# A change to a kernel

A Trainium2 kernel in raw Bass. Each change is traced through the code before it is run; then its result is given, and at the end why.

## The inputs

From the reference program:

~~~python
D_MODEL = 2048
BATCH = 1
SEQ = 256
DEPTH = 2
D_MIX = D_MODEL
EPS = 1e-6
SWA_HEAD_DIM = 64
SWA_HEADS = D_MIX // 2 // SWA_HEAD_DIM
SWA_KV_HEADS = 4
SWA_GROUP = SWA_HEADS // SWA_KV_HEADS
SWA_WIDTH = SWA_HEADS * SWA_HEAD_DIM
SWA_KV_WIDTH = SWA_KV_HEADS * SWA_HEAD_DIM
WINDOW = 128
ROT_DIM = SWA_HEAD_DIM // 4
ROPE_THETA = 500000.0
SG_WIDTH = D_MIX // 4
SG_GROUPS = 8
SG_GROUP_DIM = SG_WIDTH // SG_GROUPS
SG_CHUNK = 128
GLA_HEADS = 4
GLA_WIDTH = D_MIX // 4
GLA_DV = GLA_WIDTH // GLA_HEADS
GLA_DK = GLA_DV // 2
GLA_KEY_WIDTH = GLA_HEADS * GLA_DK
GLA_GATE_RANK = 16
GLA_GATE_TAU = 16.0
GLA_CHUNK = 64
IN_SIZES = (SWA_WIDTH, SWA_KV_WIDTH, SWA_KV_WIDTH,
            SG_WIDTH, SG_WIDTH,
            GLA_KEY_WIDTH, GLA_KEY_WIDTH, GLA_WIDTH,
            GLA_GATE_RANK,
            D_MIX)
IN_PROJ_WIDTH = SWA_WIDTH + 2 * SWA_KV_WIDTH + 2 * SG_WIDTH + 2 * GLA_KEY_WIDTH + GLA_WIDTH + GLA_GATE_RANK + D_MIX
HEAD_DIM = 128
N_HEADS_A = 12
def setup_inputs(seed=0):
    out = dict(first_inputs(seed))
    for name, value in second_inputs(seed + 1).items():
        if name != "x":
            out[name + "_2"] = value
    return out
def setup_inputs(seed=0):
    import zlib
    import numpy as np
    out = dict(_drawn_inputs(seed))
    spreads = {}
    factors = {'b_mod': 3.039,
     'g_post': 2.669,
     'swa_sinks': 8.0,
     'sg_b': 2.745,
     'sg_ln_g': 7.812,
     'sg_ln_b': 32.957,
     'gla_b_gate': 3.918,
     'gla_norm_g': 3.744,
     'b_forget_2': 64.0,
     'b_gate_2': 59.376,
     'w_up_a_2': 5.097,
     'w_up_b_2': 2.948}
    for name, (base, spread) in spreads.items():
        noise = np.random.default_rng([zlib.crc32(name.encode()), seed]).standard_normal(out[name].shape)
        drawn = base * np.exp(spread * noise) if base else spread * noise
        out[name] = __import__('jax').numpy.asarray(drawn.astype(out[name].dtype))
    for name, factor in factors.items():
        out[name] = (out[name] * factor).astype(out[name].dtype)
    return out
~~~

## The kernel

This version passes the check below. Parts that the changes do not touch are left out, as marked.

~~~python
from contextlib import ExitStack
import numpy as np
import concourse.bass as bass
from concourse import mybir
F32 = mybir.dt.float32
F32R = mybir.dt.float32r
U32 = mybir.dt.uint32
I32 = mybir.dt.int32
ACT = mybir.ActivationFunctionType
ALU = mybir.AluOpType
AX = mybir.AxisListType
P = 128
SEQ = 256
TB = SEQ // P
D = 2048
KT = D // P
CW = 512
NCW = D // CW
GK = 2
SLOTS = 4
LINE = 128
NEG = -1.0e30
DEPTH = 2
# ... lines 24 to 26 left out
HPG = CW // HD
NGRP = 2 * NH2 // HPG
KT_UP = W2 // P
ALPHA = float((2 * DEPTH) ** 0.25)
# ... lines 31 to 43 left out
    for kind, _ in chunks:
# ... lines 45 to 91 left out
    raw, whi, wlo = rings
# ... lines 93 to 95 left out
    def sb(name, shape, dt=F32):
        return ctx.enter_context(nc.sbuf_tensor(name, shape, dt))
    def sem(name):
        return ctx.enter_context(nc.semaphore(name))
# ... lines 100 to 106 left out
    qT = sb("qT", [P, HPG, SEQ])
    kT = sb("kT", [P, HPG, SEQ])
# ... lines 109 to 134 left out
    eps = sb("eps", [P, 1])
    s_hi = sem("c_hi")
    s_lo = sem("c_lo")
    s_used = sem("c_used")
    s_acc = [sem(f"c_acc{i}") for i in range(2)]
    s_tfull = sem("c_tfull")
    s_thi = sem("c_thi")
    s_tfree = [sem(f"c_tfree{i}") for i in range(2)]
# ... lines 143 to 163 left out
    s_xn = sem("c_xn")
    s_xnp = sem("c_xnp")
    s_half = sem("c_half")
# ... lines 167 to 180 left out
    def multiplied(l, c):
        return s_used, at(l, GRAN2, SLOTS + FIRST2[c] + granules2(c))
    def acc_read(l, c):
        return s_acc[c % 2], at(l, nch // 2, c // 2 + 2)
# ... lines 185 to 188 left out
    def copied(l, name):
        return s_tfree[FILL2[name] % 2], at(l, NF2 // 2, FILL2[name] // 2 + 2)
    def filled(l, name):
        return s_tfull, at(l, NF2, FILL2[name] + 1)
    def bank_t(name):
        return psT[FILL2[name] % 2]
# ... lines 195 to 208 left out
        for i, (tb, start, width) in enumerate(PIECES):
# ... lines 210 to 237 left out
            def hi(n, l=l):
                act.wait_ge(s_w[n % SLOTS], at(l, 16 * GRAN2 // SLOTS, 16 * (n // SLOTS + 1)))
                act.wait_ge(s_used, at(l, GRAN2, n + 1))
                act.activation(whi[:, n % SLOTS, :], raw[:, n % SLOTS, :], ACT.Copy).then_inc(s_hi, 1)
# ... lines 242 to 334 left out
            def link(ins):
                links[0] += 1
                ins.then_inc(s_self, 1)
                dve.wait_ge(s_self, links[0])
            def lo(n, l=l):
                dve.wait_ge(s_hi, at(l, GRAN2, n + 1))
                dve.tensor_tensor(wlo[:, n % SLOTS, :], raw[:, n % SLOTS, :], whi[:, n % SLOTS, :].bitcast(F32),
                                  ALU.subtract).then_inc(s_lo, 1)
# ... lines 343 to 371 left out
            def gained(start, width, l):
                cols = slice(start, start + width)
                dve.wait_ge(s_xs, at(l, TB, TB))
                link(dve.tensor_tensor(x[:, :, cols], x[:, :, cols],
                                       gb[:, 0, cols].unsqueeze(1).broadcast_to([P, TB, width]), ALU.mult))
                return dve.tensor_tensor(x[:, :, cols], x[:, :, cols],
                                         gb[:, 1, cols].unsqueeze(1).broadcast_to([P, TB, width]), ALU.add)
# ... lines 379 to 567 left out
            def fill(name):
                i = FILL2[name]
                pe.wait_ge(s_tfree[i % 2], at(l, NF2 // 2, i // 2 + 1))
                kind, bank = name[0], bank_t(name)
                if kind in "xyaqk":
                    if kind == "x":
                        if name[1] < 2 * NV2:
                            pe.wait_ge(s_xn, at(l, 2 * NV2, name[1] + 1))
                        else:
                            pe.wait_ge(s_xnp, at(l, 2 * (NCW - NV2), name[1] - 2 * NV2 + 1))
                        src, col = x, 2 * P * name[1]
                    elif kind == "y":
                        pe.wait_ge(s_y, at(l, NCW, name[1] // 2 + 1))
                        src, col = y, 2 * P * name[1]
                    elif kind == "a":
                        pe.wait_ge(s_att, at(l, TB * NGRP, TB * (name[1] + 1)))
                        src, col = z, 2 * P * name[2]
                    else:
                        if name[1] < 3:
                            pe.wait_ge(s_rope, at(l, NGRP, 2 * name[1] + 1 + (kind == "k")))
                        else:
                            pe.wait_ge(*acc_read(l, group_chunk(name[1]) + (kind == "k")))
                        src, col = stage, 2 * P * name[2]
                    if name in (("x", 0), ("x", 1)):
                        for k in range(4):
                            t = pe.transpose(bank[:, k * P:(k + 1) * P], x[:, name[1], k * P:(k + 1) * P], ident[:])
                    else:
                        for k in range(2):
                            for tb in range(TB):
                                t = pe.transpose(bank[:, k * SEQ + tb * P:k * SEQ + (tb + 1) * P],
                                                 src[:, tb, col + k * P:col + (k + 1) * P], ident[:])
                else:
                    pe.wait_ge(s_exp, at(l, 3 * NGRP, 3 * name[1] + name[2] + 1))
                    for k in range(4):
                        t = pe.transpose(bank[:, k * P:(k + 1) * P], prob[:, name[2], k * P:(k + 1) * P], ident[:])
                t.then_inc(s_tfull, 1)
# ... lines 604 to 636 left out
            def accumulate(c, g, order):
                ahead, alow = (ahi, alo) if CHUNKS2[c][0] == "u" else (xhi, xlo)
                products = ((ahead, whi), (alow, whi), (ahead, wlo))
                n = FIRST2[c] + g
                for q, k, tb in order:
                    a, b = products[q]
                    kk = GK * g + k
                    m = pe.matmul(acc[c % 2][:, tb, :], a[:, kk, tb * P:(tb + 1) * P],
                                  b[:, n % SLOTS, k * CW:(k + 1) * CW], start=(kk == 0 and q == 0),
                                  stop=(kk == GK * granules2(c) - 1 and q == 2))
                return m
# ... lines 648 to 651 left out
            def one_row(c, g, tb):
                n = FIRST2[c] + g
                if tb == 0:
                    high(n)
                accumulate(c, g, [(q, k, tb) for q in (0, 1) for k in range(GK)])
                if tb == 0:
                    low(n)
                return accumulate(c, g, [(2, k, tb) for k in range(GK)])
            def leading():
                fill(("x", 0))
                if l == 0:
                    fill(("x", 1))
                pe.wait_ge(*copied(l, ("x", 0)))
                pe.wait_ge(s_acc[0], at(l, nch // 2, 1))
                for g in range(LEAD):
                    one_row(0, g, 0)
                    if g == 0 and l:
                        fill(("x", 1))
                pe.wait_ge(*copied(l, ("x", 1)))
                for g in range(LEAD):
                    one_row(0, g, 1).then_inc(s_used, 1)
                    if g == 0:
                        fill(("x", 2))
            def closing():
                c = nch - 1
                last = range(granules2(c) - CLOSING[l], granules2(c))
                for tb in range(TB):
                    for g in last:
                        m = one_row(c, g, tb)
                        if tb == 1:
                            m.then_inc(s_used, 1)
                        elif g == last[-1]:
                            m.then_inc(s_half, 1)
# ... lines 685 to 732 left out
        for kind, j in CHUNKS2:
# ... lines 734 to 742 left out
A_HEADS = 16
A_HD = 64
A_W = A_HEADS * A_HD
A_KV = 4
A_KVW = A_KV * A_HD
# ... lines 748 to 750 left out
S_W = D // 4
# ... lines 752 to 755 left out
G_DK = 64
G_KW = G_HEADS * G_DK
# ... lines 758 to 764 left out
CHUNKS1 = [("gqk", A_W + 2 * A_KVW + 2 * S_W), ("gv", A_W + 2 * A_KVW + 2 * S_W + 2 * G_KW), ("kv", A_W),
# ... lines 766 to 769 left out
GPC = KT // GK
NCH1 = len(CHUNKS1) + NCW
GRAN1 = NCH1 * GPC
R_OUT = len(CHUNKS1) * GPC
# ... lines 774 to 778 left out
AHEAD = SLOTS - 1
TOGETHER = (4, 3)
def place(l, r):
    n = TOGETHER[l]
    return (r % n, r // n) if r < n * GPC else divmod(r, GPC)
def done(l, c):
    return max(r for r in range(GRAN1) if place(l, r)[0] == c) + 1
EARLY = 2 * KT
LATE = [(0, 2, kt, half) for kt in range(KT) for half in range(2)]
LATE += [(1, third, kt, half) for kt in range(KT) for third in range(2) for half in range(2)]
LATE += [(1, 2, kt, half) for kt in range(KT) for half in range(2)]
# ... lines 790 to 795 stand in the diff
    steps += [(1, 21 + 2 * i) for i in range(32)]
    return {step: i for i, step in enumerate(steps)}
LATE_AT = late_steps()
assert sorted(LATE_AT.values()) == list(range(len(LATE)))
SCALED = [max(i for i, m in enumerate(LATE) if m[:2] == (1, 1) and m[2] == 2 * j + 1) for j in range(GPC)]
GATED = [max(i for i, m in enumerate(LATE) if m[:2] == (l, 2)) for l in range(DEPTH)]
# ... lines 802 to 819 left out
def ring_uses(item):
    if item in ITEM:
        return ITEM[item] // RING + 1 + (R_RING // SLOTS if ITEM[item] % RING < SLOTS else 0)
    return item[1] // SLOTS + 1
def h_fill(l, r):
    c, g = place(l, r)
# ... lines 826 to 836 stand in the diff
        out += [("ak", l, 0), ("ak", l, 1)]
    if r in (39, 46):
        out += [("aq", l, (r - 39) // 7, 0), ("aq", l, (r - 39) // 7, 1)]
    for grp, b in enumerate(R_SWA):
# ... lines 841 to 874 left out
FILL1 = {name: i for i, name in enumerate(n for s in STEPS1 for n in fills1(*s))}
UNIT1 = {name: i for i, name in enumerate(n for s in STEPS1 for n in units1(*s))}
def first_block(nc, ctx, x, rings, ps, dram, ident, s_next=None):
    raw, whi, wlo = rings
# ... lines 879 to 881 left out
    def sb(name, shape, dt=F32):
        return ctx.enter_context(nc.sbuf_tensor(name, shape, dt))
    def sem(name):
        return ctx.enter_context(nc.semaphore(name))
    hhi = sb("hhi", [P, KT, SEQ], F32R)
    hlo = sb("hlo", [P, KT, SEQ], F32R)
# ... lines 888 to 890 left out
    gain = sb("gain", [P, D])
    stage = sb("b_stage", [P, TB, CW])
    zt = sb("zt", [P, TB, CW])
    scr = sb("scr", [P, 6, CW])
    rt = sb("rt", [P, CW])
    av = sb("av", [P, TB, A_KVW])
    kT = sb("b_kT", [P, A_KV, SEQ])
    qT = sb("b_qT", [P, A_HEADS // 2, SEQ])
# ... lines 899 to 905 left out
    one = sb("b_one", [P, 1])
# ... lines 907 to 922 left out
    shift = sb("shift", [P, DEPTH, KT])
    scale = sb("scale", [P, DEPTH, KT])
# ... lines 925 to 933 left out
    sq = sb("sq", [P, TB, NCW])
    rms = sb("rms", [P, 2, TB])
    gsq = sb("gsq", [P, 2, TB, G_HEADS])
    stats = sb("b_stats", [P, TB, 6])
    mv = sb("b_mv", [P, TB, 2])
# ... lines 939 to 944 stand in the diff
    s_used = sem("b_used")
    s_acc = [sem(f"b_acc{i}") for i in range(2)]
    s_tfull = sem("b_tfull")
    s_thi = sem("b_thi")
    s_tfree = [sem(f"b_tfree{i}") for i in range(2)]
# ... lines 950 to 963 left out
    s_mcol = sem("b_mcol")
# ... lines 965 to 972 left out
    s_sq = sem("b_sq")
    s_half = sem("b_half")
    s_osq = sem("b_osq")
    s_ssum = sem("b_ssum")
    s_rms = sem("b_rms")
    s_xn = sem("b_xn")
    s_h = sem("b_h")
# ... lines 980 to 991 left out
    s_var = sem("b_var")
    s_std = sem("b_std")
# ... lines 994 to 999 stand in the diff
    lnr = sgl[:, 1, :].rearrange("p (a n) -> p a n", a=2)
    gv = gain[:, 0:TB * CW].rearrange("p (b n) -> p b n", b=TB)
    gqT, gkT = gain[:, TB * CW:(TB + 1) * CW], gain[:, (TB + 1) * CW:(TB + 2) * CW]
    kk = scr[:, 4:6, :]
    qq = [y[:, :, (2 + i) * CW:(3 + i) * CW] for i in range(2)]
    xT = [qT[:].rearrange("p h t -> p (h t)"), gain[:]]
    big = [mraw[:].rearrange("p a n -> p (a n)"), scr[:, 0:4, :].rearrange("p a n -> p (a n)"),
           sgl[:].rearrange("p a n -> p (a n)"), y[:, 0, :], y[:, 1, :]]
# ... lines 1008 to 1016 stand in the diff
    def chunk(l, name):
        return l * NCH1 + (len(CHUNKS1) + name if isinstance(name, int) else C1[name])
    def multiplied(c):
        l, k = divmod(c, NCH1)
        return s_used, GRAN1 * l + done(l, k)
    def split(n):
        return s_lo, n + 1
# ... lines 1024 to 1028 left out
    def bank_a(c):
        return quad[c % NCH1] if outside(c) else acc[turn(c) % 2]
    def acc_sem(c):
        return s_four[c % NCH1 - 2] if outside(c) else s_acc[turn(c) % 2]
    def acc_read(c):
        return acc_sem(c), c // NCH1 + 1 if outside(c) else turn(c) // 2 + 1
    def acc_free(c):
        return acc_sem(c), c // NCH1 if outside(c) else turn(c) // 2
# ... lines 1037 to 1042 left out
    def filled(name):
        return s_tfull, FILL1[name] + 1
    def copied(name):
        return s_tfree[FILL1[name] % 2], FILL1[name] // 2 + 1
    def bank_t(name):
        return psT[FILL1[name] % 2]
    def split_index(name):
        return GPC * (2 * name[1] + (name[0] == "y")) + name[2]
# ... lines 1051 to 1059 left out
        kind, i = item
# ... lines 1061 to 1082 left out
        for tb in range(TB):
# ... lines 1084 to 1143 left out
    def _(act):
        def hi(n):
            act.wait_ge(*landed(("w", n)))
            if n >= SLOTS:
                act.wait_ge(s_used, n - SLOTS + 1)
            act.activation(whi[:, n % SLOTS, :], slot(("w", n)), ACT.Copy).then_inc(s_hi, 1)
        def fill_copy(name, dst, rows=P, n=CW):
            act.wait_ge(*filled(name))
            act.activation(dst, bank_t(name)[0:rows, 0:n], ACT.Copy).then_inc(s_tfree[FILL1[name] % 2], 1)
        def fill_hi(name):
            if name[0] == "h":
                _, l, i = name
                if l == 0:
                    act.wait_ge(s_mcol, i + 1)
                else:
                    act.wait_ge(*filled(name))
                    act.wait_ge(s_mcol, GPC + i + 1)
                if i >= 2:
                    act.wait_ge(s_h, GPC * l + i - 1)
                src = zt[:, i % 2, :]
                for k in range(2):
                    kt, cols = 2 * i + k, slice(k * SEQ, (k + 1) * SEQ)
                    last = act.activation(src[:, cols], (bank_t(name) if l else xT_of(i))[:, cols], ACT.Identity,
                                          scale=scale[:, l, kt:kt + 1], bias=shift[:, l, kt:kt + 1])
                if l:
                    last.then_inc(s_tfree[FILL1[name] % 2], 1)
                else:
                    last.then_inc(s_aff, 1)
                act.wait_ge(*(copied(name) if l else (s_aff, i + 1)))
            else:
                act.wait_ge(*filled(name))
                act.wait_ge(s_used, GRAN1 * name[1] + R_OUT - GPC + y_tile(name[2]) // GK + 1)
# ... lines 1176 to 1223 stand in the diff
                    act.wait_ge(s_ang, 1)
                    act.activation(cs[:].rearrange("p a b n -> p (a b n)"),
                                   ang[:, 0:2].rearrange("p a b n -> p (a b n)"), ACT.Sin).then_inc(s_trig, 1)
                if R_OUT <= r < R_OUT + GPC:
                    fill_hi(("y", l, r - R_OUT))
                if r == R_CG - 5 + 4 * (1 - l):
                    act.wait_ge(s_par, 16 * n_par * (l + 1))
                    act.activation(wghi[:], wg[:], ACT.Copy).then_inc(s_wg, 1)
                if r == done(l, C1["gqk"]) + 3:
                    c = chunk(l, "gqk")
                    act.wait_ge(*multiplied(c))
                    act.activation(stage[:, :, 0:G_KW], bank_a(c)[:, :, 0:G_KW], ACT.Copy, scale=G_DK ** -0.5)
                    act.activation(stage[:, :, G_KW:], bank_a(c)[:, :, G_KW:], ACT.Copy).then_inc(acc_sem(c), 1)
# ... lines 1237 to 1290 left out
                for grp, b in enumerate(R_SWA):
                    if 5 <= r - b <= 7:
# ... lines 1293 to 1297 left out
                        for i in range(n):
                            p = act.activation(scr[:, u, i * w:(i + 1) * w], scr[:, u, i * w:(i + 1) * w], ACT.Exp,
                                               bias=mx[:, u, i:i + 1], accum_out=den[:, min(u, 1), h0 + i:h0 + i + 1])
# ... lines 1301 to 1317 left out
                if r in (R_GO + 3, R_GO + 4):
                    tb = r - R_GO - 3
                    act.wait_ge(*filled(("go", l, tb)))
                    act.activation(y[:, tb, 3 * CW:], bank_t(("go", l, tb))[:], ACT.Copy)\
                        .then_inc(s_tfree[FILL1["go", l, tb] % 2], 1)
# ... lines 1323 to 1326 left out
                if r in R_Z:
                    i = R_Z.index(r)
                    c = chunk(l, f"z{Z_ORDER[i]}")
                    act.wait_ge(*multiplied(c))
                    if i == 0:
                        act.wait_ge(*filled(("sg", l, 1)))
                    else:
# ... lines 1334 to 1348 stand in the diff
        def link(ins):
            links[0] += 1
            ins.then_inc(s_self, 1)
            dve.wait_ge(s_self, links[0])
        def lo(n):
            dve.wait_ge(s_hi, n + 1)
            dve.tensor_tensor(wlo[:, n % SLOTS, :], slot(("w", n)), whi[:, n % SLOTS, :].bitcast(F32),
                              ALU.subtract).then_inc(s_lo, 1)
        def fill_lo(name):
            dve.wait_ge(s_thi, split_index(name) + 1)
            if name[0] == "h":
                k, src = 2 * name[2], zt[:, name[2] % 2, :]
                signal = s_h
            else:
                k, src = y_tile(name[2]), bank_t(name)[:]
# ... lines 1364 to 1366 left out
        def tile(n):
            dve.wait_ge(s_m[n % len(big)], 16 * (n // len(big) + 1))
            kt, third = n // 2, 1 - n % 2
            dve.scalar_tensor_tensor(out=big[n % len(big)], in0=big[n % len(big)], scalar=1.0, in1=crow[:], op0=ALU.mult,
                                     op1=ALU.mult, accum_out=mcol[:, third, kt, 0:1]).then_inc(s_macc, 1)
        def late(i):
            _, third, kt, part = LATE[i]
            dve.wait_ge(*landed(("m", i)))
            dve.scalar_tensor_tensor(out=slot(("m", i)), in0=slot(("m", i)), scalar=1.0,
                                     in1=crow[:, part * MOD_W:(part + 1) * MOD_W], op0=ALU.mult, op1=ALU.mult,
                                     accum_out=mcol[:, third, kt, part:part + 1]).then_inc(s_macc, 1)
        def summed(third, kts):
            link(dve.tensor_tensor(mcol[:, third, kts, 0], mcol[:, third, kts, 0], mcol[:, third, kts, 1], ALU.add))
        def columns_of(l, j):
# ... lines 1381 to 1390 left out
            link(dve.scalar_tensor_tensor(out=scale[:, l, kts], in0=mcol[:, 1, kts, 0], scalar=1.0,
                                          in1=mbias[:, l, 1, kts], op0=ALU.add, op1=ALU.add))
            dve.tensor_tensor(scale[:, l, kts], scale[:, l, kts], gpre[:, l, kts], ALU.mult).then_inc(s_mcol, 1)
        def gate_columns(l):
            if l:
                dve.wait_ge(*copied(("gt", l - 1)))
            dve.wait_ge(s_macc, EARLY + GATED[l] + 1)
# ... lines 1398 to 1425 stand in the diff
            t1, t2 = v4[:, :, :, 0:half], v4[:, :, :, half:ROT]
            n = TB * heads * half
# ... lines 1428 to 1469 left out
        def angles():
# ... lines 1471 to 1489 left out
            dve.tensor_scalar(a, t, -1.0, float(np.pi / 2), ALU.mult, ALU.add).then_inc(s_ang, 1)
        dve.memset(ones[:], 1.0).then_inc(s_mem, 1)
        dve.memset(eps[:], EPS).then_inc(s_mem, 1)
# ... lines 1493 to 1510 stand in the diff
                        tile(n)
                    columns_of(0, r // 4)
# ... lines 1513 to 1519 stand in the diff
                if l == 0 and h_fill(l, r) is not None:
# ... lines 1521 to 1528 stand in the diff
                if r == R_CG + 6:
                    name = ("gl", l)
                    flat = la[:].rearrange("p b n -> p (b n)")
                    dve.wait_ge(*unit_full(name))
                    dve.tensor_tensor(la[:], bank_s(name)[:].rearrange("p (b n) -> p b n", b=TB),
                                      gbias[:].unsqueeze(1).broadcast_to([P, TB, G_KW]), ALU.add)\
# ... lines 1535 to 1537 left out
                    dve.tensor_tensor(zt[:, 0, :], zt[:, 0, :], flat, ALU.min).then_inc(s_neg, 1)
# ... lines 1539 to 1546 left out
                for i in range(-1, len(LEVELS)):
# ... lines 1548 to 1555 left out
                    if r == (R_LEVEL + 6 + 3 * i if i >= 0 else R_LEVEL + 1):
                        for odd in range(2):
# ... lines 1558 to 1560 left out
                            if i == 0:
                                dst = stx[:].rearrange("p (k o) t -> p k o t", o=2)[:, :, odd, :]
# ... lines 1563 to 1623 left out
                if r in (68, 69):
                    tb = r - 68
                    name = ("sg", l, tb)
                    dve.wait_ge(*filled(name))
                    dve.tensor_tensor(rt[:].rearrange("p (g e) -> p g e", e=S_GD),
                                      bank_t(name)[:].rearrange("p (g e) -> p g e", e=S_GD),
                                      sgb[:].unsqueeze(2).broadcast_to([P, S_G, S_GD]), ALU.add)\
                        .then_inc(s_tfree[FILL1[name] % 2], 1)
                    dve.wait_ge(*copied(name))
                    link(dve.tensor_tensor(y[:, tb, 2 * CW:3 * CW], y[:, tb, 2 * CW:3 * CW], rt[:], ALU.mult))
                if r - 1 in R_Z:
                    j = Z_ORDER[R_Z.index(r - 1)]
                    dve.wait_ge(*acc_read(chunk(l, f"z{j}")))
# ... lines 1637 to 1643 stand in the diff
                    if i in GATED:
# ... lines 1645 to 1661 stand in the diff
        pe.wait_ge(s_c, 16)
        for j in range(NCW):
            t = pe.matmul(quad[j // TB][:, j % TB, :], ones[0:1, :], crow[0:1, j * CW:(j + 1) * CW], start=True, stop=True)
        t.then_inc(s_crow, 1)
        pe.wait_ge(s_ident, 16)
        def fill(name):
            i, bank, kind, l = FILL1[name], bank_t(name), name[0], name[1]
            need(pe, (s_tfree[i % 2], i // 2))
            if kind == "x":
                for tb in range(TB):
                    pe.wait_ge(s_x[tb], 16)
                pe.wait_ge(s_xn, NCW)
                for k in range(2):
                    for tb in range(TB):
# ... lines 1676 to 1681 stand in the diff
                pe.wait_ge(s_xn, NCW * l + name[2] // 2 + 1)
                src, cols = y, [P * (2 * name[2] + k) for k in range(2)]
            elif kind == "y":
                pe.wait_ge(s_ym, NCW * l + name[2] // 2 + 1)
                src, cols = y, [P * (y_tile(name[2]) + k) for k in range(2)]
            elif kind in ("gq", "gk"):
                pe.wait_ge(*acc_read(chunk(l, "gqk")))
                src, cols = stage, [(kind == "gk") * G_KW + k * P for k in range(2)]
            elif kind == "ak":
                pe.wait_ge(s_rope, 3 * l + 1)
                src, cols = kk, [P * (2 * name[2] + k) for k in range(2)]
            elif kind == "gt":
                pe.wait_ge(s_gcol, l + 1)
                pe.transpose(bank[0:KT, 0:P], gcol[:], ident[:]).then_inc(s_tfull, 1)
                return
            elif kind == "aq":
                pe.wait_ge(s_rope, 3 * l + 2 + name[2])
                src, cols = qq[name[2]], [P * (2 * name[3] + k) for k in range(2)]
# ... lines 1700 to 1749 left out
        def unit(name):
# ... lines 1751 to 1763 left out
            elif kind == "sc":
# ... lines 1765 to 1780 left out
                for k, (kcol, qcol) in enumerate(spans):
                    for half, out in enumerate((bank, pair_bank)):
                        rows = slice(half * G_DK, (half + 1) * G_DK)
# ... lines 1784 to 1787 left out
            elif kind == "s":
                _, _, grp, tb, odd = name
# ... lines 1790 to 1792 left out
                if tb == 0:
                    if grp == 0:
                        for k in range(2):
                            pe.wait_ge(*copied(("ak", l, k)))
                    for k in range(2):
                        pe.wait_ge(*copied(("aq", l, grp // 2, k)))
                w = (tb + 1) * P
                for i in range(2):
                    for half, out in enumerate((bank, bank_s(("s", l, grp, tb, 1)))):
                        rows = slice(half * A_HD, (half + 1) * A_HD)
                        m = pe.matmul(out[:, i * w:(i + 1) * w], qT[rows, 2 * grp + i, tb * P:(tb + 1) * P],
                                      kT[rows, grp, 0:w], start=True, stop=True)
# ... lines 1805 to 1811 stand in the diff
            if (l, r) == (0, R_CG):
                for i in (2, 3):
                    pe.wait_ge(*acc_read(i))
            for name in fills1(l, r):
                fill(name)
            for name in units1(l, r):
                unit(name)
# ... lines 1819 to 1852 stand in the diff
    half = ROT // 2
    inv = np.float32(500000.0) ** (-(np.arange(half, dtype=np.float32) * np.float32(2.0 / ROT)))
    s, t = np.arange(P)[:, None], np.arange(P)[None, :]
# ... lines 1856 to 1860 left out
        after = (t // (2 * m)) * 2 * m + m
# ... lines 1862 to 1916 left out
def program(nc, dram):
    with ExitStack() as ctx:
        def sb(name, shape, dt=F32):
            return ctx.enter_context(nc.sbuf_tensor(name, shape, dt))
        sb("border", [P, LINE // 4 * 3])
        x = sb("x", [P, TB, D])
        ident = sb("ident", [P, P])
        rings = (sb("raw", [P, SLOTS, GK * CW]), sb("whi", [P, SLOTS, GK * CW], F32R),
                 sb("wlo", [P, SLOTS, GK * CW], F32R))
        acc = [ctx.enter_context(nc.psum_tensor(f"acc{i}", [P, TB, CW], F32)) for i in range(2)]
        psT = ctx.enter_context(nc.psum_tensor("psT", [P, TB, CW], F32))
        psS = ctx.enter_context(nc.psum_tensor("psS", [P, TB, CW], F32))
# ... lines 1929 to 1933 left out
def kernel(x, c, positions, w_mod, b_mod, g_pre, g_post, w_in, w_out, swa_sinks, sg_w, sg_b, sg_ln_g, sg_ln_b,
# ... lines 1935 to 1944 left out
    dram = {name: nc.dram_tensor(f"in_{name}", a.shape, mybir.dt.from_np(a.dtype), kind="ExternalInput").ap()
            for name, a in arrays.items()}
    dram["out"] = nc.dram_tensor("out_x", (SEQ, D), F32, kind="ExternalOutput").ap()
    dram["gate"] = nc.dram_tensor("gate_rows", (D,), F32).ap()
    dram["cum"] = nc.dram_tensor("cum_rows", (NH2, SEQ), F32).ap()
# ... lines 1950 to 1952 left out
~~~

## The check

Each version is built for the chip and then run in the instruction-level simulator with its race detector on. The run must end, and the outputs must be finite and agree with the reference within bounds. A version can fail by a data race, a semaphore race, a deadlock, NaN or inf, wrong values, a read of memory that it has not written, or a refusal by the build. The simulator fills memory that was never written with NaN and refuses most reads of bytes that still belong to an earlier tile. The race detector takes semaphore waits and drains, with what follows from them, as order. Queue order serves between TensorE's matmuls and transposes, except in the row-tile case below; on another engine it does not order a compute instruction's write after an earlier compute instruction's read, whatever the distance. It also counts as data races, when nothing orders them, two engines on one PSUM bank and 32-partition quadrant, reads included; two matmuls from different row tiles of one tiling mode into one bank and quadrant; and two Pool instructions in which different Q7 cores both read or both write the same 16 partitions, the cores being counted from each operand's start partition. A wait on an engine's compute instruction covers its earlier compute instructions. Most reads of SBUF or PSUM bytes last written under another tensor's name are refused, padding included.

## Change 1, to the kernel above

~~~diff
--- before.py
+++ after.py
@@ -790,6 +790,9 @@
 R_RING = TOGETHER[0] * GPC
 R_FULL = (62, 63, 64, 70, 71, 77, 99, 119)
 RING = SLOTS + 2
+CLOSE1 = 2
+LEAD1 = AHEAD
+QUARTER = GK * P
 def late_steps():
     steps = [(0, r) for r in range(R_RING, GRAN1) if r not in R_FULL]
     steps += [(1, 1 + i) for i in range(16)]
@@ -826,11 +829,11 @@
     return g if c == 0 else None
 def h_steps(l, r):
     n = TOGETHER[l]
-    return [r // n + 2] if l and r % n == 0 and r // n + 2 < GPC else []
+    return [r // n + 1] if l and r and r % n == 0 and r // n + 1 < GPC else []
 def fills1(l, r):
     if r < 0:
         return [("x", 0, i) for i in range(GPC)]
-    out = [("h", l, i) for i in ([0, 1] if l and r == 0 else []) + h_steps(l, r)]
+    out = [("hr", l, 0), ("hr", l, 1), ("h", l, 1)] if l and r == 0 else [("h", l, i) for i in h_steps(l, r)]
     if r == 34:
         out += [("gq", l), ("gk", l)]
     if r == 37:
@@ -939,6 +942,10 @@
     diag = sb("diag", [P, TB, P])
     lstd = sb("lstd", [P, 2, TB])
     eps = sb("b_eps", [P, 1])
+    cross = sb("cross", [P, TB, 2, NCW])
+    crosses = sb("crosses", [P, TB, 2])
+    ssq = sb("ssq", [P, TB])
+    rms_in = sb("rms_in", [P, 2, TB])
     s_w = [sem(f"b_w{i}") for i in range(RING)]
     s_hi = sem("b_hi")
     s_lo = sem("b_lo")
@@ -994,6 +1001,11 @@
     s_vn = sem("b_vn")
     s_ym = sem("b_ym")
     s_xd = sem("b_xd")
+    s_yq = sem("b_yq")
+    s_qsq = sem("b_qsq")
+    s_xa = sem("b_xa")
+    s_rhi = sem("b_rhi")
+    s_rlo = sem("b_rlo")
     s_self = sem("b_self")
     block = ctx.enter_context(nc.Block())
     sgw = sgl[:, 0, :].rearrange("p (g n) -> p g n", n=P)
@@ -1008,9 +1020,9 @@
     quad = [acc[0], acc[1], ps_s, ps_t]
     def xT_of(i):
         return xT[i // 4][:, (i % 4) * CW:(i % 4 + 1) * CW]
-    def junk(l):
-        tile = scr[:].rearrange("p a n -> p (a n)") if l else y[:, 0, :]
-        return tile.bitcast(mybir.dt.bfloat16)
+    junk = scr[:].rearrange("p a n -> p (a n)").bitcast(mybir.dt.bfloat16)
+    junk_q = qT[:].rearrange("p h t -> p (h t)").bitcast(mybir.dt.bfloat16)
+    junk_c = kT[:].rearrange("p h t -> p (h t)")
     def need(eng, sv):
         if sv[1] > 0:
             eng.wait_ge(*sv)
@@ -1176,48 +1188,68 @@
                 src = bank_t(name)[:]
             k = 2 * name[2] if name[0] == "h" else y_tile(name[2])
             act.activation(hhi[:, k:k + 2, :], src.rearrange("p (k t) -> p k t", k=2), ACT.Copy).then_inc(s_thi, 1)
-        def root(n):
-            act.wait_ge(s_ssum, n + 1)
-            act.activation(rms[:, 0, :], rms[:, 1, :], ACT.Sqrt, scale=1.0 / D, bias=eps[:, 0:1]).then_inc(s_rms, 1)
-        def x_squares(l):
-            for j in range(NCW):
-                if l:
-                    act.wait_ge(s_xd, NCW * (l - 1) + j + 1)
-                for tb in range(TB):
-                    last = act.activation(junk(l)[:, (TB * j + tb) * CW:(TB * j + tb + 1) * CW],
-                                          x[:, tb, j * CW:(j + 1) * CW], ACT.Square, accum_out=sq[:, tb, j:j + 1])
-                last.then_inc(s_sq, 1)
-        def out_chunk(l, j):
-            c = chunk(l, j)
+        def root(n, dst, src):
+            act.wait_ge(s_ssum, n)
+            act.activation(dst, src, ACT.Sqrt, scale=1.0 / D, bias=eps[:, 0:1]).then_inc(s_rms, 1)
+        def fill_hi_row(tb):
+            name, cols = ("hr", 1, tb), slice(tb * P, (tb + 1) * P)
+            act.wait_ge(*filled(name))
+            act.wait_ge(s_mcol, GPC + 1)
+            src = zt[:, 0, :].rearrange("p (k t) -> p k t", k=2)[:, :, cols]
+            bank = bank_t(name).rearrange("p (k t) -> p k t", k=2)[:, :, cols]
+            for k in range(GK):
+                last = act.activation(src[:, k, :], bank[:, k, :], ACT.Identity, scale=scale[:, 1, k:k + 1],
+                                      bias=shift[:, 1, k:k + 1])
+            last.then_inc(s_tfree[FILL1[name] % 2], 1)
+            act.wait_ge(*copied(name))
+            act.activation(hhi[:, 0:GK, cols], src, ACT.Copy).then_inc(s_thi if tb else s_rhi, 1)
+        def normalise(j, start, stop):
+            act.wait_ge(s_xd, j + 1)
             for tb in range(TB):
-                if tb == 0 and j == NCW - 1:
-                    act.wait_ge(s_half, l + 1)
-                else:
-                    act.wait_ge(*multiplied(c))
-                k = TB * j + tb
-                act.activation(junk(1)[:, k * CW:(k + 1) * CW], bank_a(c)[:, tb, :], ACT.Square,
-                               accum_out=sq[:, tb, j:j + 1]).then_inc(s_osq, 1)
+                last = act.activation(y[:, tb, start:stop], x[:, tb, start:stop], ACT.Identity,
+                                      scale=rms_in[:, 1, tb:tb + 1])
+            last.then_inc(s_xn, 1)
+        def out_squares(l, j, tb):
+            k = TB * j + tb
+            act.activation(junk[:, k * CW:(k + 1) * CW], bank_a(chunk(l, j))[:, tb, :], ACT.Square,
+                           accum_out=sq[:, tb, j:j + 1]).then_inc(s_osq, 1)
+        def gained_squares(j, tb):
+            k = TB * j + tb
+            return act.activation(junk_q[:, k * CW:(k + 1) * CW], y[:, tb, j * CW:(j + 1) * CW], ACT.Square,
+                                  accum_out=cross[:, tb, 1, j:j + 1])
+        def turn_rows(l):
+            act.activation(one[:], eps[:, 0:1], ACT.Sqrt)
+            for tb in range(TB):
+                act.wait_ge(*(multiplied(chunk(l, NCW - 1)) if tb else (s_half, l + 1)))
+                out_squares(l, NCW - 1, tb)
+                if l == 0:
+                    if tb:
+                        fill_hi_row(0)
+                    act.wait_ge(s_yq, tb + 1)
+                    gained_squares(NCW - 1, tb).then_inc(s_qsq, 1)
+                root(2 + 2 * TB * l + (2 - l) * tb, rms[:, 0, tb:tb + 1], rms[:, 1, tb:tb + 1])
+                if l == 0:
+                    root(3 + 2 * tb, rms_in[:, 0, tb:tb + 1], ssq[:, tb:tb + 1])
         act.wait_ge(s_mem, 2)
         act.wait_ge(s_x[0], 16)
-        act.activation(qT[:].rearrange("p h t -> p (h t)").bitcast(mybir.dt.bfloat16)[:, 0:D], x[:, 0, :], ACT.Square, accum_out=rms[:, 1, 0:1]).then_inc(s_sq, NCW)
+        act.activation(qT[:].rearrange("p h t -> p (h t)").bitcast(mybir.dt.bfloat16)[:, 0:D], x[:, 0, :], ACT.Square, accum_out=ssq[:, 0:1]).then_inc(s_sq, 1)
         act.wait_ge(s_crow, 1)
         for j in range(NCW):
             bank = quad[j // TB][:, j % TB, :]
             t = act.activation(crow[:, j * CW:(j + 1) * CW], bank, ACT.Silu)
         t.then_inc(s_silu, 1)
-        act.wait_ge(s_sq, NCW)
-        root(0)
+        act.wait_ge(s_sq, 1)
+        root(1, rms[:, 0, :], ssq[:])
         for i in range(GPC):
             fill_copy(("x", 0, i), xT_of(i))
         for l in range(DEPTH):
-            if l:
-                x_squares(l)
-                root(2 * l)
             for r in range(GRAN1):
-                if l and h_fill(l, r) is not None:
+                if l and h_fill(l, r):
                     fill_hi(("h", l, h_fill(l, r)))
                 if l == 0 or r >= AHEAD:
                     hi(GRAN1 * l + r)
+                if l and r in (1, 4, 7):
+                    normalise(1 + r // 3, CW * (1 + r // 3), CW * (2 + r // 3))
                 if l == 0 and r in [1] + list(range(2 * TOGETHER[0] - 1, TOGETHER[0] * GPC, TOGETHER[0])):
                     fill_hi(("h", l, r // TOGETHER[0]))
                 if (l, r) == (0, 24):
@@ -1334,15 +1366,27 @@
                         act.wait_ge(s_ym, NCW * l + i)
                     act.activation(stage[:], bank_a(c)[:], ACT.Silu).then_inc(acc_sem(c), 1)
                 if r >= R_OUT + GPC and (r - R_OUT) % GPC == 3:
-                    out_chunk(l, (r - R_OUT) // GPC - 1)
+                    j = (r - R_OUT) // GPC - 1
+                    act.wait_ge(*multiplied(chunk(l, j)))
+                    for tb in range(TB):
+                        out_squares(l, j, tb)
+                if l == 0 and r >= R_OUT + GPC and (r - R_OUT) % GPC == 6:
+                    j = (r - R_OUT) // GPC - 1
+                    act.wait_ge(*acc_read(chunk(l, j)))
+                    for tb in range(TB):
+                        gained_squares(j, tb)
                 if r == R_GATE[l] + AHEAD:
                     need(act, (s_gbuf, 16 * l))
                     fill_copy(("gt", l), grow[:], KT, P)
-            for r in range(AHEAD if l + 1 < DEPTH else 0):
-                hi(GRAN1 * (l + 1) + r)
-            act.activation(one[:], eps[:, 0:1], ACT.Sqrt)
-            out_chunk(l, NCW - 1)
-            root(2 * l + 1)
+            if l + 1 < DEPTH:
+                for r in range(CLOSE1):
+                    hi(GRAN1 * (l + 1) + r)
+            turn_rows(l)
+            if l + 1 < DEPTH:
+                for r in range(CLOSE1, LEAD1):
+                    hi(GRAN1 * (l + 1) + r)
+                fill_hi_row(1)
+                normalise(0, QUARTER, CW)
     @block.vector
     def _(dve):
         links = [0]
@@ -1398,28 +1442,77 @@
             summed(2, slice(0, KT))
             link(dve.tensor_tensor(gcol[:], mcol[:, 2, :, 0], mbias[:, l, 2, :], ALU.add))
             dve.tensor_tensor(gcol[:], gcol[:], gpost[:, l, :], ALU.mult).then_inc(s_gcol, 1)
-        def inverse_root(n):
-            dve.wait_ge(s_rms, n + 1)
-            link(dve.reciprocal(rms[:, 1, :], rms[:, 0, :]))
-        def row_squares(l):
-            dve.wait_ge(s_sq, NCW * (l + 1))
-            dve.tensor_reduce(rms[:, 1, :], sq[:], AX.X, ALU.add).then_inc(s_ssum, 1)
-        def normalise(j):
+        def inverse_root(n, dst, src):
+            dve.wait_ge(s_rms, n)
+            link(dve.reciprocal(dst, src))
+        def gained(l, j, tb):
             cols = slice(j * CW, (j + 1) * CW)
-            for tb in range(TB):
-                last = dve.tensor_scalar(y[:, tb, cols], x[:, tb, cols], rms[:, 1, tb:tb + 1], None, ALU.mult)
-            last.then_inc(s_xn, 1)
-        def gained(l, j):
+            return dve.tensor_tensor(y[:, tb, cols], bank_a(chunk(l, j))[:, tb, :], gain[:, cols], ALU.mult)
+        def crossed(j, tb):
             cols = slice(j * CW, (j + 1) * CW)
+            return dve.scalar_tensor_tensor(out=junk_c[:, tb * CW:(tb + 1) * CW], in0=x[:, tb, cols], scalar=2.0,
+                                            in1=y[:, tb, cols], op0=ALU.mult, op1=ALU.mult,
+                                            accum_out=cross[:, tb, 0, j:j + 1])
+        def out_chunk(l, j):
             c = chunk(l, j)
             for tb in range(TB):
                 dve.wait_ge(s_osq, TB * (NCW * l + j) + tb + 1)
-                if (j, tb) == (NCW - 1, TB - 1):
-                    dve.tensor_reduce(rms[:, 1, :], sq[:], AX.X, ALU.add).then_inc(s_ssum, 1)
                 if (j, tb) == (0, 0):
                     dve.wait_ge(s_gain, 16 * (l + 1))
-                last = dve.tensor_tensor(y[:, tb, cols], bank_a(c)[:, tb, :], gain[:, cols], ALU.mult)
+                last = gained(l, j, tb)
             last.then_inc(acc_sem(c), 1)
+            if l == 0:
+                dve.wait_ge(*acc_read(c))
+                for tb in range(TB):
+                    last = crossed(j, tb)
+                link(last)
+        def added(tb, start, stop):
+            cols = slice(start, stop)
+            return dve.scalar_tensor_tensor(out=x[:, tb, cols], in0=y[:, tb, cols], scalar=rms[:, 1, tb:tb + 1],
+                                            in1=x[:, tb, cols], op0=ALU.mult, op1=ALU.add)
+        def fill_lo_row(tb):
+            cols = slice(tb * P, (tb + 1) * P)
+            dve.wait_ge(*((s_thi, split_index(("h", 1, 0)) + 1) if tb else (s_rhi, 1)))
+            dve.tensor_tensor(hlo[:, 0:GK, cols], zt[:, 0, :].rearrange("p (k t) -> p k t", k=2)[:, :, cols],
+                              hhi[:, 0:GK, cols].bitcast(F32), ALU.subtract).then_inc(s_h if tb else s_rlo, 1)
+        def turn_row(l, tb):
+            c = chunk(l, NCW - 1)
+            dve.wait_ge(*(multiplied(c) if tb else (s_half, l + 1)))
+            gained(l, NCW - 1, tb).then_inc(s_yq, 1)
+            dve.wait_ge(s_osq, TB * (NCW * l + NCW - 1) + tb + 1)
+            dve.tensor_reduce(rms[:, 1, tb:tb + 1], sq[:, tb, :], AX.X, ALU.add).then_inc(s_ssum, 1)
+            dve.wait_ge(s_yq, TB * l + tb + 1)
+            if l:
+                inverse_root(2 + 2 * TB + tb, rms[:, 1, tb:tb + 1], rms[:, 0, tb:tb + 1])
+                for j in range(NCW):
+                    last = added(tb, j * CW, (j + 1) * CW)
+                if tb == 0:
+                    link(last)
+                else:
+                    last.then_inc(acc_sem(c), 1)
+                return
+            ins = crossed(NCW - 1, tb)
+            if tb == 0:
+                link(ins)
+            else:
+                ins.then_inc(acc_sem(c), 1)
+                dve.wait_ge(*acc_read(c))
+                fill_lo_row(0)
+            dve.wait_ge(s_qsq, tb + 1)
+            link(dve.tensor_reduce(crosses[:, tb, :], cross[:, tb, :, :], AX.X, ALU.add))
+            inverse_root(2 + 2 * tb, rms[:, 1, tb:tb + 1], rms[:, 0, tb:tb + 1])
+            link(dve.scalar_tensor_tensor(out=crosses[:, tb, 0:1], in0=crosses[:, tb, 1:2], scalar=rms[:, 1, tb:tb + 1],
+                                          in1=crosses[:, tb, 0:1], op0=ALU.mult, op1=ALU.add))
+            dve.scalar_tensor_tensor(out=ssq[:, tb:tb + 1], in0=crosses[:, tb, 0:1], scalar=rms[:, 1, tb:tb + 1],
+                                     in1=ssq[:, tb:tb + 1], op0=ALU.mult, op1=ALU.add).then_inc(s_ssum, 1)
+            link(added(tb, 0, QUARTER))
+            inverse_root(3 + 2 * tb, rms_in[:, 1, tb:tb + 1], rms_in[:, 0, tb:tb + 1])
+            dve.tensor_scalar(y[:, tb, 0:QUARTER], x[:, tb, 0:QUARTER], rms_in[:, 1, tb:tb + 1], None, ALU.mult)\
+                .then_inc(s_xa, 1)
+        def rest_added(start, stop):
+            for tb in range(TB):
+                last = added(tb, start, stop)
+            last.then_inc(s_xd, 1)
         def rope(src, heads):
             half = ROT // 2
             v4 = src.rearrange("p b (h e) -> p b h e", e=A_HD)
@@ -1493,18 +1586,13 @@
         dve.wait_ge(s_mem, 2)
         dve.wait_ge(s_x[1], 16)
         dve.scalar_tensor_tensor(out=gain[:], in0=x[:, 1, :], scalar=1.0, in1=x[:, 1, :], op0=ALU.mult, op1=ALU.mult,
-                                 accum_out=rms[:, 1, 1:2]).then_inc(s_ssum, 1)
-        inverse_root(0)
+                                 accum_out=ssq[:, 1:2]).then_inc(s_ssum, 1)
+        inverse_root(1, rms[:, 1, :], rms[:, 0, :])
         dve.wait_ge(s_ident, 16)
         for tb in range(TB):
             dve.tensor_scalar(diag[:, tb, :], ident[:], rms[:, 1, tb:tb + 1], None, ALU.mult).then_inc(s_xn, NCW // TB)
         dve.wait_ge(s_silu, 1)
         for l in range(DEPTH):
-            if l:
-                row_squares(l)
-                inverse_root(2 * l)
-                for j in range(2):
-                    normalise(j)
             for r in range(GRAN1):
                 if l == 0 and h_fill(l, r) is not None:
                     for n in range(4 * (r // 4), 4 * (r // 4) + 4):
@@ -1513,7 +1601,7 @@
                 if (l, r) == (0, 10):
                     dve.wait_ge(s_const, 48)
                     angles()
-                if l and h_fill(l, r) is not None:
+                if l and h_fill(l, r):
                     fill_lo(("h", l, h_fill(l, r)))
                 if l == 0 or r >= AHEAD:
                     lo(GRAN1 * l + r)
@@ -1521,8 +1609,8 @@
                     fill_lo(("h", l, h_fill(l, r)))
                 if R_OUT <= r < R_OUT + GPC:
                     fill_lo(("y", l, r - R_OUT))
-                if l and r in (2, 4):
-                    normalise(1 + r // 2)
+                if l and r in (2, 5):
+                    rest_added(CW * (2 + r // 3), CW * (3 + r // 3))
                 if r == R_CG - 4 + 4 * (1 - l):
                     dve.wait_ge(s_wg, 2 * l + 1)
                     dve.tensor_tensor(wglo[:], wg[:], wghi[:].bitcast(F32), ALU.subtract).then_inc(s_wg, 1)
@@ -1637,7 +1725,7 @@
                     dve.tensor_tensor(y[:, :, j * CW:(j + 1) * CW], y[:, :, j * CW:(j + 1) * CW], stage[:], ALU.mult)\
                         .then_inc(s_ym, 1)
                 if r >= R_OUT + GPC and (r - R_OUT) % GPC == 3:
-                    gained(l, (r - R_OUT) // GPC - 1)
+                    out_chunk(l, (r - R_OUT) // GPC - 1)
                 if (l, r) in LATE_AT:
                     i = LATE_AT[l, r]
                     late(i)
@@ -1645,17 +1733,17 @@
                         gate_columns(GATED.index(i))
                     if i in SCALED:
                         columns_of(1, SCALED.index(i))
-            for r in range(AHEAD if l + 1 < DEPTH else 0):
-                lo(GRAN1 * (l + 1) + r)
-            gained(l, NCW - 1)
-            inverse_root(2 * l + 1)
-            dve.wait_ge(*acc_read(chunk(l, NCW - 1)))
-            for j in range(NCW):
-                cols = slice(j * CW, (j + 1) * CW)
-                for tb in range(TB):
-                    last = dve.scalar_tensor_tensor(out=x[:, tb, cols], in0=y[:, tb, cols], scalar=rms[:, 1, tb:tb + 1],
-                                                    in1=x[:, tb, cols], op0=ALU.mult, op1=ALU.add)
-                last.then_inc(s_xd, 1)
+            if l + 1 < DEPTH:
+                for r in range(CLOSE1):
+                    lo(GRAN1 * (l + 1) + r)
+            for tb in range(TB):
+                turn_row(l, tb)
+            if l + 1 < DEPTH:
+                for r in range(CLOSE1, LEAD1):
+                    lo(GRAN1 * (l + 1) + r)
+                fill_lo_row(1)
+                rest_added(QUARTER, CW)
+                rest_added(CW, 2 * CW)
     @block.tensor
     def _(pe):
         pe.wait_ge(s_mem, 2)
@@ -1676,6 +1764,14 @@
                         kt = 2 * name[2] + k
                         t = pe.matmul(bank[:, k * SEQ + tb * P:k * SEQ + (tb + 1) * P], x[:, tb, kt * P:(kt + 1) * P],
                                       diag[:, tb, :], start=True, stop=True)
+                t.then_inc(s_tfull, 1)
+                return
+            if kind == "hr":
+                tb = name[2]
+                pe.wait_ge(s_xa, tb + 1)
+                for k in range(GK):
+                    t = pe.transpose(bank[:, k * SEQ + tb * P:k * SEQ + (tb + 1) * P], y[:, tb, k * P:(k + 1) * P],
+                                     ident[:])
                 t.then_inc(s_tfull, 1)
                 return
             if kind == "h":
@@ -1805,7 +1901,54 @@
                         if half == 0 and i == 1:
                             m.then_inc(s_sfull, 1)
             m.then_inc(s_sfull, 1)
+        products = ((hhi, whi), (hlo, whi), (hhi, wlo))
+        def accumulate(l, r, order):
+            c, g = place(l, r)
+            gc, n = NCH1 * l + c, GRAN1 * l + r
+            for q, k, tb in order:
+                a, b = products[q]
+                kt = (y_tile(g) if c >= len(CHUNKS1) else GK * g) + k
+                m = pe.matmul(bank_a(gc)[:, tb, :], a[:, kt, tb * P:(tb + 1) * P], b[:, n % SLOTS, k * CW:(k + 1) * CW],
+                              start=(g == 0 and k == 0 and q == 0),
+                              stop=(g == GPC - 1 and k == GK - 1 and q == 2))
+            return m
+        def one_row(l, r, tb):
+            n = GRAN1 * l + r
+            if tb == 0:
+                pe.wait_ge(s_hi, n + 1)
+            accumulate(l, r, [(q, k, tb) for q in (0, 1) for k in range(GK)])
+            if tb == 0:
+                pe.wait_ge(*split(n))
+            return accumulate(l, r, [(2, k, tb) for k in range(GK)])
+        def closing(l):
+            rows = range(GRAN1 - CLOSE1, GRAN1)
+            for r in rows:
+                m = one_row(l, r, 0)
+            m.then_inc(s_half, 1)
+            for r in rows:
+                one_row(l, r, 1).then_inc(s_used, 1)
+        def leading():
+            fill(("hr", 1, 0))
+            pe.wait_ge(s_rlo, 1)
+            for r in range(LEAD1):
+                need(pe, acc_free(NCH1 + place(1, r)[0]))
+                if r == LEAD1 - 1:
+                    fill(("hr", 1, 1))
+                one_row(1, r, 0)
+            pe.wait_ge(s_h, GPC + 1)
+            for r in range(LEAD1):
+                one_row(1, r, 1).then_inc(s_used, 1)
+                if r == 0:
+                    fill(("h", 1, 1))
         for l, r in STEPS1:
+            if l and r < LEAD1:
+                if r == 0:
+                    leading()
+                continue
+            if r >= GRAN1 - CLOSE1:
+                if r == GRAN1 - CLOSE1:
+                    closing(l)
+                continue
             if (l, r) == (0, 3):
                 for i in (GPC - 2, GPC - 1):
                     pe.wait_ge(*copied(("x", 0, i)))
@@ -1819,34 +1962,19 @@
             if r < 0:
                 continue
             c, g = place(l, r)
-            gc = NCH1 * l + c
             if c == 0:
                 pe.wait_ge(s_h, GPC * l + g + 1)
             if r >= R_OUT and c == len(CHUNKS1):
                 pe.wait_ge(*copied(("y", l, g)))
             if g == 0:
-                need(pe, acc_free(gc))
+                need(pe, acc_free(NCH1 * l + c))
             if (l, r) == (0, 0):
                 pe.wait_ge(s_silu, 1)
             n = GRAN1 * l + r
             pe.wait_ge(s_hi, n + 1)
-            products = ((hhi, whi), (hlo, whi), (hhi, wlo))
-            steps = [(q, k, tb) for q in (0, 1) for k in range(GK) for tb in range(TB)]
-            steps += [(2, k, tb) for k in range(GK) for tb in range(TB)]
-            if r == GRAN1 - 1:
-                steps = [(q, k, tb) for tb in range(TB) for q in range(3) for k in range(GK)]
-            for i, (q, k, tb) in enumerate(steps):
-                if q == 2 and all(p < 2 for p, _, _ in steps[:i]):
-                    pe.wait_ge(*split(n))
-                a, b = products[q]
-                kt = (y_tile(g) if c >= len(CHUNKS1) else GK * g) + k
-                tile = slice(tb * P, (tb + 1) * P)
-                m = pe.matmul(bank_a(gc)[:, tb, :], a[:, kt, tile], b[:, n % SLOTS, k * CW:(k + 1) * CW],
-                              start=(g == 0 and k == 0 and q == 0),
-                              stop=(g == GPC - 1 and k == GK - 1 and q == 2))
-                if r == GRAN1 - 1 and (q, k, tb) == (2, GK - 1, 0):
-                    m.then_inc(s_half, 1)
-            m.then_inc(s_used, 1)
+            accumulate(l, r, [(q, k, tb) for q in (0, 1) for k in range(GK) for tb in range(TB)])
+            pe.wait_ge(*split(n))
+            accumulate(l, r, [(2, k, tb) for k in range(GK) for tb in range(TB)]).then_inc(s_used, 1)
 def y_tile(i):
     return (CW // P) * Z_ORDER[i // 2] + GK * (i % 2)
 def first_constants():
~~~

### Trace

1. The hunks in order:
- Constants CLOSE1=2, LEAD1=AHEAD=3, QUARTER=256.
- `h_steps`/`fills1`: new fills ("hr",1,0/1); h tiles come one step earlier.
- New SBUF `cross`, `crosses`, `ssq`, `rms_in`; new semaphores s_yq, s_qsq, s_xa, s_rhi, s_rlo.
- `junk`, `junk_q` (over qT) and `junk_c` (over kT) replace `junk(l)`.
- ACT: `root` takes a count and operands; `fill_hi_row`, `normalise`, `out_squares`, `gained_squares` and `turn_rows` arrive; `x_squares` goes.
- ACT loop: normalise at r 1, 4, 7; gained_squares at offset 6; a split tail around `turn_rows`.
- DVE: `gained(l,j,tb)`, `crossed`, `out_chunk`, `added`, `fill_lo_row`, `turn_row`, `rest_added`; the old tail goes.
- PE: "hr" fills, `accumulate`, `one_row`, `closing`, `leading`; the main loop skips the closing and leading granules.

2. Numbers. GPC = 16/2 = 8. The input width without the rank-16 gate is 5632, so 11 chunks; with NCW=4, NCH1=15, GRAN1=120 and R_OUT=88. The last chunk is 14, granules 112 to 119; closing covers 118 and 119.

3. Setup. Row 0's sum goes to `ssq[:, 0:1]` on ACT, and s_sq reaches 1. Row 1's sum goes to `ssq[:, 1:2]` on DVE, and s_ssum reaches 1. `root(1, rms[:, 0, :], ssq[:])` follows `act.wait_ge(s_sq, 1)` and s_ssum >= 1, so both columns are written under that name before the read. s_rms becomes 1 and `inverse_root(1, ...)` waits for 1. This closes.

4. Do the root counts match over the turn? Layer 0, tb 0: reduce makes s_ssum 2, root(2) makes s_rms 2, inverse_root(2). The ssq update makes s_ssum 3, root(3), inverse_root(3). tb 1 takes 4 and 5. Layer 1 has `2 + 2 * TB * l + (2 - l) * tb` = 6, 7 on ACT, and `2 + 2 * TB + tb` = 6, 7 on DVE. The counts agree.

5. Can closing and the hi tail lock? hi(120) needs s_used >= 117 and hi(121) needs 118; granules 0 to 117 supply these before closing needs anything. hi(122) needs 119, which row 1 of granule 118 supplies, and that call stands after `turn_rows`. PE's closing needs s_hi 119 and 120, issued in the ordinary loop. This closes.

6. Can the turn lock? PE's `fill(("hr", 1, 0))` follows closing and waits s_xa >= 1, which DVE's turn_row(0,0) gives at its end. ACT's tb=1 trip issues out_squares first, then `fill_hi_row(0)`, then waits s_yq 2, which DVE gives without needing s_rhi. DVE's tb=1 trip signals acc_sem, then waits s_rhi 1. PE waits s_rlo 1, then reaches acc_free, already signalled. The ("hr",1,1) fill waits s_xa 2 from the end of turn_row(0,1), which does not need that PE work. ("h",1,1) waits s_xn 5: the setup gave 4, and normalise(0) gives the fifth after s_xd 1 from `rest_added`. No cycle is visible.

7. PSUM in the turn. ACT, l=0, tb=0: `act.wait_ge(*(multiplied(chunk(l, NCW - 1)) if tb else (s_half, l + 1)))`, then `out_squares(l, NCW - 1, tb)`, which reads `bank_a(chunk(l, j))[:, tb, :]`, here chunk 14, row tile 0. A [P, 512] fp32 row fills one 2 KiB bank.
DVE, l=0, tb=0: `dve.wait_ge(*(multiplied(c) if tb else (s_half, l + 1)))`, then `gained(l, NCW - 1, tb)`, whose first input is `bank_a(chunk(l, j))[:, tb, :]`, the same bank, all 128 partitions.
Is one of these reads ordered after the other?

8. Test in the direction ACT then DVE. The wait `dve.wait_ge(s_osq, TB * (NCW * l + NCW - 1) + tb + 1)`, value 7, stands after gained, not before. The last thing DVE waited for from ACT before gained is in `lo(121)`: s_hi >= 122, which hi(121) gives ahead of out_squares. So DVE may start before ACT's read is finished.

9. Test the other direction. ACT's wait `act.wait_ge(s_yq, tb + 1)` comes after out_squares. Before out_squares, ACT has only hi(121), a Sqrt on `eps` and the s_half wait. No wait on s_yq precedes the read. Both engines are therefore released by the same s_half increment and read the same bank without order.

10. Does the removed code show what held this? The old `gained` ran `dve.wait_ge(s_osq, ...)` before its tensor_tensor, and the new `out_chunk` keeps that for j=0 to 2. Only `turn_row` puts the read first. The Trainium skill's PSUM page states that any two engines on one bank and quadrant at once collide, a ScalarE read with a VectorE read included, and may return wrong data. The check counts reads against reads too.

11. tb=1 repeats it: both sides wait `multiplied(chunk 14)`, s_used >= 120, then read bank row 1. ACT's s_yq 1 wait covers only DVE's row 0 read. Layer 1 has the same lines, with s_half 2.

12. PE against these reads: row 0 is finished when s_half rises, and row 1 matmuls write the other 2 KiB bank of the pair. That part is clean.

13. Other places. `crossed` writes `junk_c` over kT, and `gained_squares` writes `junk_q` over qT; the attention readers of those come from units well before R_OUT, and accumulators waited on in between cover them. The operands are legal: one PSUM input for gained, SBUF for the rest. In `leading`, the ACT write to `zt` columns 0:128 of each k and the row 1 columns are disjoint. `hhi` rows 0 to 127 of tiles 0 and 1 are rewritten after closing's matmuls on row 0, whose completion the chain through s_half, s_xa and s_tfull covers; row 1 is covered through s_used.

14. Weighing. Counts and waits form no cycle and no operand looks illegal. The unordered pair in steps 7 to 11 stands on every schedule, because no chain joins ACT's Square and DVE's multiply on the last output chunk's bank. The expected first failure is a data race in the form of a PSUM bank conflict at the turn of layer 0.

Verdict before the run: it fails with a data race (chance of passing: 4 in 100).

### Result

The version failed with a data race.

~~~text
PsumBankConflict: PSUM bank conflict (core 0): Activation READ(acc0) and the earlier DVE READ(acc0) both use PSUM bank 0, partitions 0-31, and nothing orders them: the earlier instruction is DVE instruction #506 and engine Activation is only synchronized with DVE instructions through #503.
Prior Instruction I-3229 : DVE TensorTensor wait:S[b_half]>=1 out=[dt.float32@b_y_set+1536:[[4096, 128], [1, 512]]] in=[dt.float32@acc0_set:[[1024, 128], [1, 512]], dt.float32@gain_set+1536:[[2048, 128], [1, 512]]] op=AluOpType.mult  update:S[b_yq]++1
Current Instruction I-1559 : ACT Activation wait:S[b_half]>=1 out=[dt.bfloat16@scr_set+3072:[[6144, 128], [1, 512]], dt.float32@sq_set+3:[[8, 128], [1, 1]]] in=[dt.float32@acc0_set:[[1024, 128], [1, 512]], 0, 1, 0] func=ActivationFunctionType.Square  update:S[b_osq]++1
~~~

## Trying a fix

Steps 7 to 11 found this fault. The message pairs DVE I-3229, the multiply of `gained`, with ACT I-1559, the Square of `out_squares`, both released by `b_half` >= 1 and both reading acc0 in PSUM bank 0. The repair moves the existing `s_osq` wait ahead of `gained`, for both rows and both layers.

~~~diff
--- before.py
+++ after.py
@@ -1479,6 +1479,6 @@
             c = chunk(l, NCW - 1)
             dve.wait_ge(*(multiplied(c) if tb else (s_half, l + 1)))
+            dve.wait_ge(s_osq, TB * (NCW * l + NCW - 1) + tb + 1)
             gained(l, NCW - 1, tb).then_inc(s_yq, 1)
-            dve.wait_ge(s_osq, TB * (NCW * l + NCW - 1) + tb + 1)
             dve.tensor_reduce(rms[:, 1, tb:tb + 1], sq[:, tb, :], AX.X, ALU.add).then_inc(s_ssum, 1)
             dve.wait_ge(s_yq, TB * l + tb + 1)
~~~

ACT raises `s_osq` when its Square completes, so DVE's multiply is ordered after the read of the same bank. No count changes. ACT issues `out_squares` for row 1 before `fill_hi_row(0)` and before its `s_yq` wait, so the earlier wait closes no cycle. The remaining risk is a second fault that the first one hid: buffer reuse in the new turn, or a left-out line that still waits on `s_xd`. Chance of passing: 77 in 100.

The patched version passed the check.

The run confirms the moved wait in both rows and both layers, and shows neither a deadlock nor a second fault; the patched version was not run on a chip. The patch cures the fault. It gives up only the unordered overlap of ACT's Square with DVE's multiply on one row, and changes no count. `out_chunk` already has this order.

## Why change 1 failed

The deciding rule is that two engines on one bank and quadrant must be ordered, reads included. The check and the Trainium skill's PSUM page agree on it. Before the change, the old `gained` had its `s_osq` wait ahead of the multiply.

A chip would be harmed too wherever the reads overlap, which is likely since one increment releases both. That page reports a collision error and mostly wrong data for a ScalarE read against a VectorE read.

The trace in hindsight. Steps 7 to 9 decided it. Step 11's repeats in row 1 and layer 1 follow from the code but are not reported; the patched version's moved wait covers them.

Step 1 is false where it says "h tiles come one step earlier": at a given `r` the new `h_steps` returns tile `r // n + 1` instead of `r // n + 2`, so tiles 2 to 7 come one step of `n` granules later. Step 13 is false where it says "one PSUM input for gained, SBUF for the rest": `out_squares` reads `bank_a` and `fill_hi_row` reads `bank_t`, both PSUM, legal on ScalarE. Its claim that earlier waits cover the old readers of qT and kT rests on left-out lines. The recounted values 7, 117, 118, 119 and 122 hold. The passing run shows no deadlock in the patched version, which keeps the closing and leading order, and this agrees with steps 5 and 6.

To carry over. When a change moves a PSUM access ahead of a wait, or releases ScalarE and VectorE with one semaphore, check whether both touch one bank in the same 32-partition quadrant. If they do, one access must be ordered after the other's completion, by a wait or a chain of waits, even if both only read.
